# A change to a kernel

A Trainium2 kernel in raw Bass. Each change is traced through the code before it is run; then its result is given, and at the end why.

## The inputs

From the reference program:

~~~python
D_MODEL = 1024
BATCH = 1
SEQ = 256
DEPTH = 1
DEC_BATCH = 8
DEC_SEQ = 8
PAST_LEN = 1024
PAGE_SIZE = 128
HEAD_DIM = 64
NSA_HEADS = D_MODEL // 128
NSA_KV_GROUPS = 2
NSA_REP = NSA_HEADS // NSA_KV_GROUPS
CMP_BLOCK = 32
CMP_STRIDE = 16
CMP_HIDDEN = 2 * HEAD_DIM
SEL_BLOCK = 64
N_SEL = 16
WINDOW = 512
DIFF_HEADS = D_MODEL // 256
DIFF_DV = 2 * HEAD_DIM
ROT_DIM = HEAD_DIM // 4
ROPE_THETA = 500000.0
N_EXPERTS = 32
TOP_K = 4
D_FF = D_MODEL
SWIGLU_LIMIT = 7.0
SWIGLU_ALPHA = 1.702
RMS_EPS = 1e-5
Q_BLOCK = 128
SEL_Q_BLOCK = 32
EXPERT_BLOCK = 128
FORCE_BONUS = 1e4
SCALE = HEAD_DIM ** -0.5
Q_NSA_W = NSA_HEADS * HEAD_DIM
KV_NSA_W = 2 * NSA_KV_GROUPS * HEAD_DIM
GATE_NSA_W = 3 * NSA_HEADS
Q_DIFF_W = DIFF_HEADS * 2 * HEAD_DIM
V_DIFF_W = DIFF_HEADS * DIFF_DV
IN_COLS = Q_NSA_W + 3 * KV_NSA_W + GATE_NSA_W + 2 * Q_DIFF_W + V_DIFF_W + 2 * D_MODEL
kernel_name = 'nsa_diffattn_gated_moe_step'
~~~

The reference program's inputs, by name, type and shape:

~~~text
x_prompt: float32 [1, 256, 1024]
x_sample: float32 [8, 8, 1024]
cache_cmp_kv: float32 [1, 80, 128, 2, 2, 64]
cache_sel_kv: float32 [1, 80, 128, 2, 2, 64]
state_win_kv: float32 [1, 8, 512, 2, 2, 64]
cache_diff_k: float32 [1, 80, 128, 4, 2, 64]
cache_diff_v: float32 [1, 80, 128, 4, 128]
page_table: int32 [8, 8]
norm_mix: float32 [1, 1024]
w_in: float32 [1, 1024, 4888]
cmp_pe: float32 [1, 2, 32, 64]
w_cmp1: float32 [1, 2, 2048, 128]
w_cmp2: float32 [1, 2, 128, 64]
diff_lambda: float32 [1, 4, 64]
diff_subln: float32 [1, 128]
w_br_nsa: float32 [1, 512, 1024]
w_br_diff: float32 [1, 512, 1024]
w_out: float32 [1, 1024, 1024]
norm_ffn: float32 [1, 1024]
w_router: float32 [1, 1024, 32]
b_router: float32 [1, 32]
w_gate_up: float32 [1, 32, 1024, 2048]
b_gate_up: float32 [1, 32, 2048]
w_down: float32 [1, 32, 1024, 1024]
b_down: float32 [1, 32, 1024]
norm_final: float32 [1024]
~~~

## The kernel

This version passes the check below. Parts that the changes do not touch are left out, as marked.

~~~python
import numpy as np
import concourse.bass as bass
from concourse import mybir
from contextlib import ExitStack
F32 = mybir.dt.float32
BF16 = mybir.dt.bfloat16
I32 = mybir.dt.int32
U32 = mybir.dt.uint32
ALU = mybir.AluOpType
ACT = mybir.ActivationFunctionType
AX = mybir.AxisListType.X
SP, POOL = mybir.EngineType.SP, mybir.EngineType.Pool
D = 1024
KD = D // 128
SEQ = 256
NB, NT = 8, 8
NS = NB * NT
NTOK = SEQ + NS
ROWS = (128, 128, NS)
# ... lines 20 to 31 left out
NE, TOPK, DFF = 32, 4, 1024
# ... lines 33 to 39 left out
BS = 64
NBLK_OVER = 20
NBLK = NE + NBLK_OVER
# ... lines 43 to 94 left out
        at, where = 0, {}
# ... lines 96 to 100 left out
class Steps:
    def __init__(self, eng, own, primed=()):
        self.eng, self.default, self.base, self.last = eng, own, {}, None
        self.n = {s.name: 1 for s in primed}
    def __call__(self, ins, sem=None):
        sem = sem or self.default
        self.n[sem.name] = self.n.get(sem.name, 0) + 1
        ins.then_inc(sem, 1)
        self.last = (sem, self.n[sem.name])
    def own(self):
        sem, n = self.last
        self.eng.wait_ge(sem, self.base.get(sem.name, 0) + n)
    def enter(self, i, per, first=0):
# ... lines 114 to 121 left out
        self.base, self.last = {}, None
def build(nc, io, const_a, at_a, const_b, at_b):
    ctx = ExitStack()
    with ctx:
        sem = lambda name: ctx.enter_context(nc.semaphore(name))
        arena = ctx.enter_context(nc.sbuf_tensor("arena", [128, 53200], F32))
        PS = ctx.enter_context(nc.psum_tensor("PS", [128, 8 * 512], F32))
        def at(off, *dims):
            n = int(np.prod(dims))
            v = arena[:, off:off + n]
            if len(dims) == 2:
                return v.rearrange("p (a b) -> p a b", b=dims[1])
            if len(dims) == 3:
                return v.rearrange("p (a b c) -> p a b c", b=dims[1], c=dims[2])
            if len(dims) == 4:
                return v.rearrange("p (a b c d) -> p a b c d", b=dims[1], c=dims[2], d=dims[3])
            return v
        def bank(k, n=512, off=0):
            return PS[:, 512 * k + off:512 * k + off + n]
# ... lines 141 to 203 left out
        def load(eng, name, dst, src, **kw):
# ... lines 205 to 207 left out
            eng.dma_start(dst, src, **kw).then_inc(loaded[name][0], 16)
        def arrived(eng, name):
            eng.wait_ge(loaded[name][0], loaded[name][1])
# ... lines 211 to 259 left out
        def gates_stored(eng, n):
            eng.wait_ge(gate_stored[n % 2], sum(32 if gate_unit(m)[1] == 2 else 16 for m in range(n % 2, n + 1, 2)))
# ... lines 262 to 269 left out
        def out_done(eng, n, sems=tp_out):
            eng.wait_ge(sems[0], n // 2 + 1)
            if n >= 1:
                eng.wait_ge(sems[1], (n + 1) // 2)
# ... lines 274 to 313 left out
        def past(eng, s, n):
            eng.wait_ge(s, n + 1)
# ... lines 316 to 335 left out
        FIRST_KEYS = tuple(range(-NPAGE, 0))
# ... lines 337 to 342 left out
        def groups_out(e, i, n, final=False):
            first = sum(group_engine(m) == e for m in FIRST_KEYS)
# ... lines 345 to 348 left out
        def group_out(eng, i, name, final=False):
# ... lines 350 to 352 left out
        def l_out_done(eng, i, n, final=False):
# ... lines 354 to 363 left out
        def cmp_pages(eng, pages, i, b, these=range(NPAGE), first=False):
            cmp_d = io["cache_cmp_kv"][0].rearrange("n p c g d -> n p (c g d)")
            for pg in these:
                if pg % RUN == 0 and (b or not first):
                    eng.wait_ge(cmp_turned, i * 4 + (2 * b - 1 + pg // RUN) if not first else pg // RUN + 1)
                eng.dma_start(in_runs(cmp_raw, pg // RUN, pg % RUN),
                              cmp_d[bass.ds(pages[pg], 1)].rearrange("a (n r k) f -> (a r) n k f", r=4, k=RUN)).then_inc(cmp_in[pg // RUN], 16)
        def win_pages(eng, i):
            win_d = io["state_win_kv"][0].rearrange("n p c g d -> n p (c g d)")
            for b in range(2):
                eng.dma_start(win_raw[:, b], win_d[bass.ds(2 * i + b, 1)].rearrange("a (p r) n -> (a p) r n", r=RUN)).then_inc(win_in[b], 16)
# ... lines 375 to 409 left out
        def pool_attention(pool, st):
# ... lines 411 to 425 left out
            for n in range(12):
# ... lines 427 to 436 left out
                else:
                    for h in range(2):
                        pool.dma_start(gate_pre[0:NS, c0 + 256 * h:c0 + 256 * h + 256], gate_stage[n % 2][64 * h:64 * h + 64, 0:256]).then_inc(gate_stored[n % 2], 16)
# ... lines 440 to 649 left out
        def l_evac(eng, st, i, name, copy, final=False, n=None):
# ... lines 651 to 709 left out
        def act_attention(act, st):
# ... lines 711 to 715 left out
            def turn(i, final):
                def ev(*names):
                    for name in names:
                        if not (final and name[:2] == "nk"):
                            assert group_engine(group_at(name, final), final) == 0, name
                            l_evac(act, st, i, name, copy, final)
                def exp(k, turn_k, out, src, sums):
                    act.wait_ge(l_nmx, i * EXPS + turn_k)
                    st(nc.scalar.activation(out, src, ACT.Exp, bias=smx[:, k:k + 1], scale=SCALE, accum_out=sums), l_exp)
# ... lines 725 to 742 left out
                st(nc.scalar.activation(sqj, osq, ACT.Square, accum_out=lsum[:, 5:6]), l_sq)
# ... lines 744 to 763 left out
        def dve_attention(dve, st):
# ... lines 765 to 771 left out
            def turn(i, final):
                def ev(*names):
                    for name in names:
                        if not (final and name[:2] == "nk"):
                            assert group_engine(group_at(name, final), final) == 1, name
# ... lines 777 to 785 left out
                newd = const("newd", NB // 2, NS)[:, bass.ds(i, 1), :].rearrange("p a n -> p (a n)")
# ... lines 787 to 805 left out
                st(V.scalar_tensor_tensor(imp, imp, lcf[:, 5:6], const("blk"), ALU.is_equal, ALU.mult))
# ... lines 807 to 809 left out
                st(V.tensor_scalar(dropm, const("blk_of"), lcf[:, 6:7], NEG, ALU.is_equal, ALU.mult))
# ... lines 811 to 820 left out
                st(V.tensor_tensor(lhalf, const("half"), lcf[:, 3:4].to_broadcast([128, 2]), ALU.mult))
                past(dve, l_sc, i * SCORES + SC_NSA)
                st.own()
                newn = const("newn", NB // 2, NS)[:, bass.ds(i, 1), :].rearrange("p a n -> p (a n)")
# ... lines 825 to 828 left out
                st(V.tensor_tensor(old, old, drop.unsqueeze(2).to_broadcast([128, 16, 16, RUN]), ALU.add))
# ... lines 830 to 862 left out
                st(V.scalar_tensor_tensor(osm.rearrange("p (a d) -> p a d", a=2), pv_nsa[:, 2].unsqueeze(1).to_broadcast([128, 2, 64]), lcf[:, 0:1],
                                          onrm[:, 0:64].unsqueeze(1).to_broadcast([128, 2, 64]), ALU.mult, ALU.add), l_osm)
# ... lines 865 to 880 left out
        lgt = alloc(3)
        gsig = at(27136, 3, 2 * D)
        x5 = at(33280, 3, D)
        mT = at(36352, KD, NTOK)
        bias16 = at(24576, 1536).bitcast(BF16)
        CONST_B = 40448
# ... lines 887 to 899 stand in the diff
            nonlocal zo
            zo += int(np.prod(dims))
            assert zo <= 53200, zo
            return at(zo - int(np.prod(dims)), *dims)
# ... lines 904 to 911 stand in the diff
        etmp = at(zo - 24 * NE, NBLK_OVER, NE)
        dtmp_at = zo - 12 * NE
        pair_cmp = at(dtmp_at, 12, NBLK // 2 - 1)
        rank1, rk, nb = zalloc(3, NE), zalloc(128), zalloc(128)
        cc, ncol, nr, ovb = zalloc(1), zalloc(1), zalloc(NE), zalloc(NE + 1)
        qq, qa, qb_ = zalloc(3, NE), zalloc(3, NE), zalloc(3, NE)
        ebf, novp, dest = zalloc(NBLK), zalloc(1), zalloc(3, TOPK)
# ... lines 919 to 930 stand in the diff
        ones16, lower16, msk16 = (zalloc(n // 2).bitcast(BF16) for n in (128, 128, 3 * NE))
        def dispatch_const(name, *dims):
            off, n = at_b[name]
            return at(CONST_B + off, *(dims or (n,)))
        br_full, m_done, z_full, x2_done = (sem(n) for n in ("br_full", "m_done", "z_full", "x2_done"))
        m_tp, m_out = sem("m_tp"), [sem("m_out_act"), sem("m_out_dve")]
        sq_done, var5, root5, hn_ready = (sem(n) for n in ("sq_done", "var5", "root5", "hn_ready"))
        lg_full, gt_in, gt_exp, msk_ready, rk_full, nb_ready, ov_full = (
            sem(n) for n in ("lg_full", "gt_in", "gt_exp", "msk_ready", "rk_full", "nb_ready", "ov_full"))
        blocks_ready, hot_ready = sem("blocks_ready"), sem("hot_ready")
        gsig_ready = sem("gsig_ready")
        pool_clear, marks_ready = sem("pool_clear"), sem("marks_ready")
        bias_ready = sem("bias_ready")
# ... lines 944 to 950 stand in the diff
                             "a_tp", "a_out", "yb_full", "y_ready"))
        comb_full, comb_added, spread_ready = sem("comb_full"), sem("comb_added"), sem("spread_ready")
        sq8, var8, root8, out_ready, out_stored = (sem(n) for n in ("sq8", "var8", "root8", "out_ready", "out_stored"))
        dx, sum_ready = sem("dve_experts_own"), sem("sum_ready")
        primed += [x_tp, yb_full, a_out, a_ready, y_ready, spread_ready]
        comb = [PS[:, 512 * b:512 * b + 1024].rearrange("p (a n) -> p a n", n=512) for b in (6, 2)]
# ... lines 957 to 959 left out
        T_ORDER = (0, 2, 1)
# ... lines 961 to 971 left out
        def m_out_done(eng, n):
            eng.wait_ge(m_out[0], n // 2 + 1)
            if n >= 1:
                eng.wait_ge(m_out[1], (n + 1) // 2)
        wgu = io["w_gate_up"][0].rearrange("e (p k) n -> e p k n", k=KD)
        wdn = io["w_down"][0].rearrange("e (h p k) n -> e p h k n", h=2, k=4)
# ... lines 978 to 984 stand in the diff
            w_nsa = io["w_br_nsa"][0].rearrange("(g r d) n -> g d r n", g=2, r=4)
            w_dif = io["w_br_diff"][0].rearrange("(k p) n -> p k n", p=128)
            for c in range(2):
                sp.wait_ge(l_hid, 2 * PAIRS_OF_SEQ - 1 + c)
                for g in range(2):
                    load(sp, "br", br_n[64 * g:64 * g + 64, 2 * c:2 * c + 2], w_nsa[g, :, 2 * c:2 * c + 2])
                for k in (c, c + 2):
                    load(sp, "br", br_d[:, k], w_dif[:, k])
                if c == 0:
# ... lines 994 to 996 left out
                    load(sp, "gates0", gsig[0:ROWS[0], 0], gate_pre[0:ROWS[0], 0:2 * D])
            past(sp, l_sc, PAIRS_OF_SEQ * SCORES)
            for t in (1, 2):
                load(sp, f"gates{t}", gsig[0:ROWS[t], t], gate_pre[0:ROWS[t], 2 * D * t:2 * D * t + 2 * D])
# ... lines 1001 to 1004 left out
            load(sp, "late", gffn, io["norm_ffn"].rearrange("a (p k) -> p (a k)", k=KD))
            load(sp, "late", gffn_kp, io["norm_ffn"].rearrange("a (k p) -> p (a k)", p=128), allow_slow_non_contiguous=True)
            load(sp, "late", wr, io["w_router"][0].rearrange("(k p) e -> p k e", p=128))
            load(sp, "late", rb, io["b_router"].to_broadcast([128, NE]))
            load(sp, "late", nfin, io["norm_final"].rearrange("(a n) -> a n", a=1).to_broadcast([128, D]))
            for s in range(3):
                load(sp, "bias", b32[32 * s:32 * s + 32, 0:2 * D], io["b_gate_up"][0])
                load(sp, "bias", b32[32 * s:32 * s + 32, 2 * D:3 * D], io["b_down"][0])
            for t in range(3):
# ... lines 1014 to 1029 stand in the diff
                    sp.wait_ge(e_used, i * 12 + (c - 7))
                    gate_up_weights(sp, first, c)
                for h in range(2):
                    sp.wait_ge(e_used, i * 12 + (h - 9))
                    down_weights(sp, late, 1, h)
                for c in range(4):
                    sp.wait_ge(e_used, i * 12 + (c - 1))
                    gate_up_weights(sp, second, c)
                for h in range(2):
                    sp.wait_ge(e_used, i * 12 + (h - 3))
                    down_weights(sp, first, 0, h)
            for c in range(4):
                sp.wait_ge(e_used, 5 + c)
                gate_up_weights(sp, 2, c)
            for h in range(2):
                sp.wait_ge(e_used, 9 + h)
                down_weights(sp, 2, 0, h)
            for c in range(4):
                sp.wait_ge(e_used, 11 + c)
                gate_up_weights(sp, 3, c)
            def pair_weights_as_freed(i, first, second):
                for c in range(4):
                    sp.wait_ge(e_used, i * 12 + (c - 7))
                    gate_up_weights(sp, first, c)
                for h in range(2):
                    sp.wait_ge(e_used, i * 12 + (h - 3))
                    down_weights(sp, first, 0, h)
                for c in range(4):
                    sp.wait_ge(e_used, i * 12 + (c - 1))
                    gate_up_weights(sp, second, c)
            def second_down(i, second):
                for h in range(2):
                    sp.wait_ge(e_used, i * 12 + (h + 3))
# ... lines 1063 to 1077 left out
            for h, k0, k1, landed in ((0, 0, 2, down_in[1][0]), (0, 2, 4, end_in[0]), (1, 0, 2, down_in[1][1]), (1, 2, 3, end_in[1]), (1, 3, 4, end_in[2])):
                if k0 == 0:
                    sp.wait_ge(e_used, more * 12 + (6 * NE - 9 + h))
                sp.dma_start(down_w[1][h][:, k0:k1], expert_rows(wdn[last, :, h, k0:k1, :], last)).then_inc(landed, 16)
# ... lines 1082 to 1086 left out
        def pool_moe(pool, st):
# ... lines 1088 to 1090 left out
            def bias_rows(u, b):
                G.tensor_copy(bsel[u][0:96], b.to_broadcast([96, BS])).then_inc(bias_row[u], 1)
# ... lines 1093 to 1101 left out
        def pe_merge(pe):
            def tp(n, items):
                if n >= 2:
                    pe.wait_ge(m_out[n % 2], n // 2)
                for src, col in items:
                    r, c = src.shape[0], src.free_size()
                    last = nc.tensor.transpose(bank(n % 2)[0:c, col:col + r], src, ident[0:r, 0:r])
                last.then_inc(m_tp, 1)
# ... lines 1110 to 1118 left out
            def out_proj(v, ks=range(KD)):
                if 0 in ks:
                    m_out_done(pe, 2 * (v // 2) + 1)
                for k in ks:
                    for v2 in ((v,) if v < 4 else (4, 5)):
                        t, nh = V3[v2]
                        r, p = ROWS[t], 64 * (v2 - 4) if v2 > 4 else 0
                        last = nc.tensor.matmul(bank(Z_BANK[v])[p:p + r], mT[:, k, 128 * t:128 * t + r], w_out[:, k, 512 * nh:512 * nh + 512], start=(k == 0), stop=(k == KD - 1))
                if KD - 1 in ks:
                    last.then_inc(z_full, 1)
            def x2_t(t, half):
                j, r = T_ORDER.index(t), ROWS[t]
                pe.wait_ge(x2_done, 2 * j + (half + 1 if t == 1 else 2))
                tp(6 + 2 * j + half, [(x5[0:r, t, 128 * k:128 * k + 128], r * (k % 4)) for k in range(4 * half, 4 * half + 4)])
            def logits(t, half):
# ... lines 1134 to 1140 stand in the diff
            rank = lambda t: bank(3 if t % 2 else 2)[:, NE * t:NE * t + NE]
            def ranks(t, s):
                return nc.tensor.matmul(rank(t), (lower16 if s == t else ones16)[0:ROWS[s]], mask(s), start=(s == 0), stop=(s == t))
            def total(s):
                return nc.tensor.matmul(rank(3), ones16[0:ROWS[s]], mask(s), start=(s == 0), stop=(s == 1))
            def count(s):
                return nc.tensor.matmul(bank(3)[0:NE, 128:129], mask(s), ones16[0:ROWS[s], 0:1], start=(s == 0), stop=(s == 1))
            def first_pick(t, ks=range(KD)):
                pe.wait_ge(hn_ready, T_ORDER.index(t) + 1)
                pe.wait_ge(pick_ready, T_ORDER.index(t) + 1)
                for k in ks:
                    last = nc.tensor.matmul(bank(4 + k // 4)[:, 128 * (k % 4):128 * (k % 4) + 128], hn[t][0:ROWS[t], 128 * k:128 * k + 128], pick[0:ROWS[t], t],
# ... lines 1153 to 1188 left out
            out_proj(3, range(7, KD))
# ... lines 1190 to 1192 left out
            first_pick(0, range(4, KD))
# ... lines 1194 to 1196 left out
            for s in T_ORDER:
                ranks(1, s)
            for s in T_ORDER:
                total(s)
            for s in T_ORDER:
# ... lines 1202 to 1206 left out
                nc.tensor.matmul(bank(7)[:, 0:NE], nb[0:NE], dispatch_const("before")[0:NE], start=True, stop=True)
# ... lines 1208 to 1213 left out
            def picked(p):
                pe.wait_ge(pick_ready, p + 3)
                for t in range(3):
                    for h in range(2):
                        last = nc.tensor.matmul(bank(h), pick[0:ROWS[t], t], hn[t][0:ROWS[t], 512 * h:512 * h + 512], start=(t == 0), stop=(t == 2))
                last.then_inc(pick_full, 1)
            def rows_t(p):
                for k in range(KD):
                    if k % 4 == 0:
                        pe.wait_ge(hg_ready, p * 2 + (k // 4 - 1))
                    last = nc.tensor.transpose(bank(k // 4)[:, 128 * (k % 4):128 * (k % 4) + 128], hg[:, 128 * k:128 * k + 128], ident)
                last.then_inc(x_tp, 1)
            def slot_marks():
# ... lines 1227 to 1242 stand in the diff
                        between[k]()
                pe.wait_ge(bias_row[u], i + 1)
                for role in range(2):
                    for h in range(2):
                        last = nc.tensor.matmul(bank(2 + role + 2 * u)[64 * h:64 * h + 64], bsel[u][0:96, 0:BS],
                                                bias16[0:96, D * role + 512 * h:D * role + 512 * h + 512], start=False, stop=True)
# ... lines 1249 to 1254 left out
            def down(i, u, between=None, final=False):
                past(pe, a_out, i * 2 + (u + 1))
                for c in range(KD):
                    if c % 4 == 0:
                        pe.wait_ge(down_in[u][c // 4], i * 16 + (IN_BASE + 16))
                    if final and c in (2, 6, 7):
                        n = (2, 6, 7).index(c)
# ... lines 1262 to 1265 left out
                    if c % 4 == 3:
                        last.then_inc(e_used, 1)
                    if c == 3 and between:
                        between()
                for h in range(2):
                    last = nc.tensor.matmul(bank(6 + u)[64 * h:64 * h + 64], bsel[u][0:96, 0:BS], bias16[0:96, 2 * D + 512 * h:2 * D + 512 * h + 512],
# ... lines 1272 to 1321 left out
        def act_merge(act, st):
            A = nc.scalar.activation
            for v, (t, nh) in enumerate(V3):
# ... lines 1325 to 1327 left out
                st(A(gv, gv, ACT.Sigmoid), gsig_ready)
            nc.scalar.activation(ssf[:, 8:9], ident[:, 0:1], ACT.Sqrt)
            def evac(n, dst):
                r = dst.free_size() // 4
                act.wait_ge(m_tp, n + 1)
                st(A(dst, bank(0)[:, 0:4 * r].rearrange("p (k n) -> p k n", k=4), ACT.Copy), m_out[0])
# ... lines 1334 to 1347 stand in the diff
                square(t, x5[0:r, t, 512 * (t == 1):D], ssf[0:r, t:t + 1])
# ... lines 1349 to 1355 stand in the diff
            st(A(gt, gt, ACT.Exp), gt_exp)
            def picked_out(p):
                act.wait_ge(pick_full, p)
                past(act, x_tp, p)
                for h in range(2):
                    A(hg[:, 512 * h:512 * h + 512], bank(h), ACT.Copy).then_inc(hg_ready, 1)
            def sigmoid(i, u):
                act.wait_ge(g1_ready, i * 2 + (u + 1))
                A(sg1, g1, ACT.Sigmoid, scale=ALPHA).then_inc(sg_ready, 1)
            def acts_out(i, u):
                act.wait_ge(a_tp, i * 2 + (u + 1))
                if not isinstance(i, int):
                    past(act, yb_full, i * 2 + (u - 1))
                A(aT[u], bank(2 + 2 * u).rearrange("p (k n) -> p k n", k=4), ACT.Copy).then_inc(a_out, 1)
            def rows_y(i, u):
                past(act, yb_full, i * 2 + (u + 1))
                if u == 0 and not (isinstance(i, int) and i == 0):
                    act.wait_ge(comb_full, i * 3)
                A(ypair[64 * u:64 * u + 64, 0:512], bank(6 + u)[0:64], ACT.Copy)
                A(ypair[64 * u:64 * u + 64, 512:D], bank(6 + u)[64:128], ACT.Copy).then_inc(y_ready, 1)
            nc.scalar.activation(ssf[:, 8:9], ident[:, 0:1], ACT.Sigmoid)
            sigmoid(0, 0)
            act.wait_ge(m_tp, 13)
            st(A(slot_tg.rearrange("p q c -> p (q c)"), bank(7)[:, 0:NBLK], ACT.Copy), m_out[0])
# ... lines 1380 to 1401 left out
            nc.scalar.activation(ssf[:, 8:9], ident[:, 0:1], ACT.Sqrt)
            past(act, yb_full, end * 2 + 2)
            A(ypair[64:128, 0:512], bank(7)[0:64], ACT.Copy).then_inc(y_ready, 1)
            def square(k):
                act.wait_ge(sum_ready, k + 1)
                if k < 2:
                    t = LAST_TILES[k]
                    r = ROWS[t]
                    st(A(sqf[t][0:r], x5[0:r, t], ACT.Square, accum_out=ssf[0:r, t:t + 1]), sq8)
                else:
                    n0 = slice(512 * (k - 2), 512 * (k - 1))
                    st(A(sqf[1][:, n0], x5[:, 1, n0], ACT.Square, accum_out=ssf[:, 6:7] if k == 2 else ssf[:, 1:2]), sq8)
            def root(t):
                r = ROWS[t]
                act.wait_ge(var8, LAST_TILES.index(t) + 1)
                st(A(ssf[0:r, 3 + t:4 + t], ssf[0:r, 3 + t:4 + t], ACT.Sqrt), root8)
# ... lines 1418 to 1424 left out
        def dve_merge(dve, st):
            V = nc.vector
            def merge(v):
# ... lines 1428 to 1432 left out
                gd = gsig[0:r, t, D + 512 * nh:D + 512 * nh + 512]
# ... lines 1434 to 1437 left out
            def evac(n, dst):
                r = dst.free_size() // 4
                dve.wait_ge(m_tp, n + 1)
                st(V.tensor_copy(dst, bank(1)[:, 0:4 * r].rearrange("p (k n) -> p k n", k=4)), m_out[1])
            def merged_out(t):
                evac(2 * t + 1, mT[:, 4:8, 128 * t:128 * t + ROWS[t]])
# ... lines 1444 to 1465 left out
            st(V.tensor_tensor(wr, wr, gffn_kp.unsqueeze(2).to_broadcast([128, KD, NE]), ALU.mult))
            dve.wait_ge(pool_clear, 1)
            arrived(dve, "disp")
            st(V.memset(lg, 0.0))
# ... lines 1470 to 1473 left out
            st(V.tensor_scalar(ohb[0:96, 0:NE], dispatch_const("expert")[0:96], dispatch_const("pmod")[0:96], None, ALU.is_equal), hot_ready)
            st(V.memset(ohb[0:96, NBLK:NBLK + 2], 0.0))
            def residual(v):
                t, nh = V3[v]
                dve.wait_ge(z_full, Z_ORDER.index(min(v, 4)) + 1)
# ... lines 1479 to 1481 left out
            def rstd(t):
                s = ssf[0:ROWS[t], 3 + t:4 + t]
                if t == 1:
                    dve.wait_ge(sq_done, 3)
                    op(V.tensor_scalar, ssf[:, 6:7], ssf[:, 6:7], 1.0 / D, EPS, ALU.mult, ALU.add)
                    dve.wait_ge(sq_done, 4)
                    st(V.scalar_tensor_tensor(s, ssf[:, 1:2], 1.0 / D, ssf[:, 6:7], ALU.mult, ALU.add), var5)
                else:
                    dve.wait_ge(sq_done, T_ORDER.index(t) + 1)
                    st(V.tensor_scalar(s, ssf[0:ROWS[t], t:t + 1], 1.0 / D, EPS, ALU.mult, ALU.add), var5)
# ... lines 1492 to 1498 stand in the diff
                for t in tiles:
                    r = ROWS[t]
                    st(V.scalar_tensor_tensor(lg[0:r, t], bank(6)[0:r, NE * t:NE * t + NE], ssf[0:r, 3 + t:4 + t], rb[0:r], ALU.mult, ALU.add))
                for t in tiles:
                    st.own()
                    st(V.max(v8[:, t], lg[:, t]))
                for t in tiles:
                    st.own()
                    st(V.max_index(i8u[:, t], v8[:, t], lg[:, t]))
# ... lines 1508 to 1510 left out
                op(V.tensor_tensor, oh[:, ts], dispatch_const("expert").unsqueeze(1).unsqueeze(1).to_broadcast([128, n, TOPK, NE]),
                   i8f[:, ts].unsqueeze(3).to_broadcast([128, n, TOPK, NE]), ALU.is_equal)
                st(V.reduce_max(msk16.rearrange("p (t e) -> p t e", e=NE)[:, ts], oh[:, ts].rearrange("p t k e -> p t e k"), AX), msk_ready)
            slot1 = dispatch_const("token")[:, 1:BS + 1]
# ... lines 1515 to 1517 left out
            def first_rows(t, p):
                st(V.tensor_tensor(pick[:, t].rearrange("p (e s) -> p e s", e=2), slot1.unsqueeze(1).to_broadcast([128, 2, BS]),
                                   rank1[:, t, 2 * p:2 * p + 2].unsqueeze(2).to_broadcast([128, 2, BS]), ALU.is_equal), pick_ready if p == 0 or t == 2 else None)
# ... lines 1521 to 1542 left out
            st(V.tensor_tensor(gt, v8[:, :, 0:TOPK], v8[:, :, 0:1].to_broadcast([128, 3, TOPK]), ALU.subtract), gt_in)
# ... lines 1544 to 1547 left out
            def steps_over(out, src, ge):
                cmp = ALU.is_ge if ge else ALU.is_gt
                op(V.tensor_scalar, out, src, float(BS), None, cmp)
                for c in range(2, NTOK // BS if NTOK % BS == 0 else NTOK // BS + 1):
                    op(V.scalar_tensor_tensor, out, src, float(BS * c), out, cmp, ALU.add)
            steps_over(ncol[0:NE], cc[0:NE], False)
            st(V.tensor_copy(nb[0:NE], ncol[0:NE].to_broadcast([NE, 128])), nb_ready)
            def rows_out(st, u, b=0):
                x = PS[:, 512 * b:512 * b + 1024].rearrange("p (k n) -> p k n", k=KD)[:, :, BS * u:BS * u + BS]
                st(V.tensor_tensor(hTm[:, :, BS * u:BS * u + BS], x, gffn.unsqueeze(2).to_broadcast([128, KD, BS]), ALU.mult), x_out)
# ... lines 1558 to 1565 left out
            op(V.tensor_tensor, gt, gt, gts.unsqueeze(2).to_broadcast([128, 3, TOPK]), ALU.mult)
# ... lines 1567 to 1571 left out
            ovb3 = ovb[:, 0:NE].unsqueeze(1).to_broadcast([128, 3, NE])
            ex3 = dispatch_const("expert").unsqueeze(1).to_broadcast([128, 3, NE])
# ... lines 1574 to 1578 left out
            op(V.scalar_tensor_tensor, qb_, qq, -float(BS), rk3, ALU.mult, ALU.add)
            op(V.scalar_tensor_tensor, qa, qa, float(BS), qb_, ALU.mult, ALU.add)
            for t in range(3):
                op(V.tensor_tensor, dtmp[:, t], oh[:, t], qa[:, t].unsqueeze(1).to_broadcast([128, TOPK, NE]), ALU.mult)
            op(V.reduce_sum, dest.rearrange("p t k -> p (t k)"), dt12, AX)
            iota, dflat = dispatch_const("token")[:, 0:2 * BS], dest.rearrange("p t k -> p (t k)")
            def pick_rows(st, dm):
                for k in range(TOPK):
                    for t in range(3):
                        d = dm[:, TOPK * t + k:TOPK * t + k + 1]
                        st(V.scalar_tensor_tensor(pick[:, t], iota, d, pick[:, t], ALU.is_equal, ALU.add) if k else
                           V.tensor_scalar(pick[:, t], iota, d, None, ALU.is_equal), pick_ready if (k, t) == (TOPK - 1, 2) else None)
                    if k < TOPK - 1:
                        st.own()
            st(V.tensor_scalar(from_pair, dflat, float(2 * BS), None, ALU.subtract))
            pf, sf = pairn.unsqueeze(2), slotn.unsqueeze(2)
            op(V.tensor_tensor, pair_cmp, dflat.unsqueeze(2).to_broadcast([128, 12, NBLK // 2 - 1]),
# ... lines 1596 to 1602 stand in the diff
                st(V.tensor_scalar(pair_tg[:, TOPK * t:TOPK * t + TOPK, :, 0], at_pair[:, TOPK * t:TOPK * t + TOPK], dispatch_const("tokid")[:, t:t + 1], None, ALU.mult),
                   marks_ready if t == 2 else None)
            def next_pick(st, p):
                st(V.tensor_scalar(from_pair, from_pair, float(2 * BS), None, ALU.subtract))
                dve.wait_ge(pick_full, p - 1)
                st.own()
                pick_rows(st, from_pair)
            op(V.tensor_tensor, nr, nr, ovb[:, 0:NE], ALU.add)
            op(V.tensor_tensor, etmp, nr.unsqueeze(1).to_broadcast([128, NBLK_OVER, NE]), dispatch_const("over").unsqueeze(2).to_broadcast([128, NBLK_OVER, NE]), ALU.is_le)
            op(V.reduce_sum, ebf[:, NE:NBLK], etmp, AX)
            op(V.tensor_scalar, ebf[:, NE:NBLK], ebf[:, NE:NBLK], float(NE - 1), None, ALU.min)
            st(V.tensor_copy(ebi, ebf))
            op(V.tensor_scalar, ohb[0:96, NE:NBLK], ebf[0:96, NE:NBLK], dispatch_const("pmod")[0:96], None, ALU.is_equal)
# ... lines 1616 to 1621 left out
            def swiglu(i, u):
# ... lines 1623 to 1629 left out
                elif not isinstance(i, int):
# ... lines 1631 to 1633 left out
            def spread_gates(st, i):
                st(V.tensor_copy(cur_tg, slot_tg[:, bass.ds(i, 1), :].rearrange("p a c -> p (a c)")))
                st.own()
                st(V.tensor_scalar(spread, dispatch_const("token"), cur_tg[:, 0:1], cur_tg[:, 1:2], ALU.is_equal, ALU.mult), spread_ready)
# ... lines 1638 to 1640 left out
            def add_rows(t, c):
# ... lines 1642 to 1644 left out
                return [V.tensor_tensor(x5[0:NS, 2, 512 * h:512 * h + 512], x5[0:NS, 2, 512 * h:512 * h + 512], bank(c)[64 * h:64 * h + 64], ALU.add) for h in range(2)]
# ... lines 1646 to 1652 left out
            with dve.Fori(1, more + (NE // 2 - 1)) as i:
# ... lines 1654 to 1666 left out
                for h in range(2):
                    v = x5[0:NS, 2, 512 * h:512 * h + 512]
# ... lines 1669 to 1681 left out
            V.tensor_copy(ypair[64:128, 512:D], bank(7)[64:128]).then_inc(y_ready, 1)
            def variance(t):
                r = ROWS[t]
                sv = ssf[0:r, 3 + t:4 + t]
                if t == 1:
                    dve.wait_ge(sq8, 4)
                    st(V.scalar_tensor_tensor(sv, ssf[:, 1:2], 1.0 / D, ssf[:, 6:7], ALU.mult, ALU.add), var8)
                else:
                    dve.wait_ge(sq8, LAST_TILES.index(t) + 1)
                    st(V.tensor_scalar(sv, ssf[0:r, t:t + 1], 1.0 / D, EPS, ALU.mult, ALU.add), var8)
            def last_rstd(t):
                sv = ssf[0:ROWS[t], 3 + t:4 + t]
                dve.wait_ge(root8, LAST_TILES.index(t) + 1)
                st(V.reciprocal(sv, sv))
            def final_norm(t):
# ... lines 1697 to 1699 left out
                st(V.scalar_tensor_tensor(x5[0:r, t], x5[0:r, t], ssf[0:r, 3 + t:4 + t], nfin[0:r], ALU.mult, ALU.mult), out_ready)
# ... lines 1701 to 1715 left out
            st(V.tensor_scalar(ssf[:, 6:7], ssf[:, 6:7], 1.0 / D, EPS, ALU.mult, ALU.add))
# ... lines 1717 to 1721 left out
        def _(sp):
# ... lines 1723 to 1740 left out
            load(sp, "small", dl, io["diff_lambda"].rearrange("a m d -> a (m d)").to_broadcast([128, 256]))
# ... lines 1742 to 1757 left out
            sp.dma_start(gate_dram, gates[0:NS, 2, :]).then_inc(gate_rows, 16)
# ... lines 1759 to 1803 left out
        def _(pe):
# ... lines 1805 to 1902 left out
            def values(s):
# ... lines 1904 to 1912 left out
                else:
                    if t and kind == "sel":
                        pe.wait_ge(nsa_out, 1)
                    n, rows = stage_groups(s) // 2, min(128, unit_keys(2 * s))
# ... lines 1917 to 1933 left out
            for s in range(n + 1):
# ... lines 1935 to 1938 left out
                for g in GATE_FIRST[s]:
                    if s - 2 in DIF:
                        pe.wait_ge(dif_out, DIF.index(s - 2) + 1)
# ... lines 1942 to 1959 left out
        def projection_out(eng, st, q, which, copy):
            for s in range(2):
                j = PAIRS[q][s]
                eng.wait_ge(pj_full, 5 * (q % 3) + 2 * s + which + 1)
                place(copy, st, j, which, bank(proj_bank(q, 2 * s + which)), 128, which)
            eng.wait_ge(pj_full, 5 * (q % 3) + 5)
# ... lines 1966 to 2007 left out
        def prompt_evac(eng, st, s, which, copy):
            if s >= 1:
                eng.wait_ge(pv_full, s)
            rows = min(128, unit_keys(2 * s))
            for j in range(stage_groups(s)):
                n = G_STAGE[s] + j
                if n % 2 == which:
                    eng.wait_ge(tp_full, n + 1)
# ... lines 2016 to 2022 left out
        def _(act):
# ... lines 2024 to 2065 left out
            for n in range(15):
# ... lines 2067 to 2072 left out
                if n == QK_HID + 4:
                    act.wait_ge(ph_full, 2)
                    act.wait_ge(pool_own, 9)
                    for c in range(2):
                        rows = slice(64 * c, 64 * c + PWIN)
# ... lines 2078 to 2093 left out
            def exps(u):
# ... lines 2095 to 2098 left out
                for m in range(4):
                    st(nc.scalar.activation(x[:, m], p[:, m], ACT.Exp, bias=nmx[:, u % 2, m:m + 1], scale=SCALE,
                                            accum_out=sm[:, u % 4, m:m + 1]), e_ready if m == 3 else None)
# ... lines 2102 to 2291 left out
def kernel(**inputs):
# ... lines 2293 to 2297 left out
    const_a, at_a, const_b, at_b = shape_constants()
    arrays, io = {}, {}
    for name in _INS:
        a = _np.ascontiguousarray(inputs[name])
        arrays["in_" + name] = a
        io[name] = nc.dram_tensor("in_" + name, a.shape, _mybir.dt.from_np(a.dtype), kind="ExternalInput").ap()
    for name, a in (("const_a", const_a), ("const_b", const_b)):
        arrays["in_" + name] = a
        io[name] = nc.dram_tensor("in_" + name, a.shape, _mybir.dt.from_np(a.dtype), kind="ExternalInput").ap()
    for name, shape in _OUTS:
        io[name] = nc.dram_tensor("out_" + name, shape, F32, kind="ExternalOutput").ap()
# ... lines 2309 to 2311 left out
~~~

## The check

Each version is built for the chip and then run in the instruction-level simulator with its race detector on. The run must end, and the outputs must be finite and agree with the reference within bounds. A version can fail by a data race, a semaphore race, a deadlock, NaN or inf, wrong values, a read of memory that it has not written, or a refusal by the build. The simulator fills memory that was never written with NaN and refuses most reads of bytes that still belong to an earlier tile.

## Change 1, to the kernel above

~~~diff
--- before.py
+++ after.py
@@ -887,13 +887,13 @@
         cstb = at(CONST_B, const_b.shape[1])
         br_n, br_d = at(10240, 4, D), at(14336, 4, D)
         w_out = at(0, KD, D)
-        hn, x2T = [at(o2, D) for o2 in (32256, 46536, 47560)], at(27648, KD, NTOK)
+        hn, x2T = [at(o2, D) for o2 in (32256, 46536, 47560)], [at(26112, KD, 128), at(39424, KD, 128), at(38912, KD, NS)]
         hg, hTm = at(31232, D), at(26112, KD, 2 * BS)
         g1, sg1, u1, av = (at(27136 + 512 * k, 512) for k in range(4))
         aT = [at(29184 + 512 * u, 4, 128) for u in range(2)]
         ypair = at(30208, D)
         sqf = [at(D * t, D) for t in range(3)]
-        gu_w = at(8192, KD, 2 * D)
+        gu_w, gu_first = at(8192, KD, 2 * D), at(27136, 2, 2 * D)
         down_w = [[at(o2, 4, D) for o2 in places] for places in ((0, 4096), (36352, 42440))]
         zo = 42440
         def zalloc(*dims):
@@ -904,8 +904,10 @@
         b32, r32 = zalloc(3 * D), zalloc(3 * D)
         mid16 = b32[:, 0:1536].bitcast(BF16)
         nfin = zalloc(D)
-        wr, rb, gffn, gffn_kp = zalloc(KD, NE), zalloc(NE), zalloc(KD), zalloc(KD)
-        lg, v8, i8 = zalloc(3, NE), zalloc(3, 8), zalloc(3, 8)
+        gffn, gffn_kp = zalloc(KD), zalloc(KD)
+        at_pair = at(zo, 12, NBLK // 2)
+        wr, rb, lg = zalloc(KD, NE), zalloc(NE), zalloc(3, NE)
+        v8, i8 = zalloc(3, 8), zalloc(3, 8)
         i8u = i8.bitcast(U32)
         i8f, gt, gts = zalloc(3, TOPK), zalloc(3, TOPK), zalloc(3)
         oh, dtmp = zalloc(3, TOPK, NE), zalloc(3, TOPK, NE)
@@ -919,12 +921,13 @@
         ebi, novi = zalloc(NBLK).bitcast(I32), zalloc(1).bitcast(I32)
         ohb = zalloc(NBLK // 2 + 1).bitcast(BF16)
         bsel = [zalloc(BS // 2).bitcast(BF16) for _ in range(2)]
-        ssf, sq5 = zalloc(9), at(30208, D)
+        ssf, sq5 = zalloc(9), at(31232, D)
         pad = zalloc(4)
         pairn, slotn = zalloc(3 * TOPK), zalloc(3 * TOPK)
         slot_tg, cur_tg = zalloc(NBLK // 2, 2), zalloc(2)
         spread = zalloc(NTOK)
-        at_slot, at_pair = at(29184, 12, 2 * BS), at(30720, 12, NBLK // 2)
+        at_slot = [at(31232, 8, 2 * BS), at(CONST_B + const_b.shape[1], 4, 2 * BS)]
+        assert CONST_B + const_b.shape[1] + 8 * BS <= 41800
         zero16 = at(dtmp_at, 256).bitcast(BF16)[0:32]
         pair_tg = zalloc(12 * NBLK).rearrange("p (a q c) -> p a q c", a=12, c=2)
         pick, from_pair = at(41800, 3, 2 * BS), zalloc(12)
@@ -944,7 +947,7 @@
         pick_ready, pick_full, hg_ready = sem("pick_ready"), sem("pick_full"), sem("hg_ready")
         gu_in, down_in, IN_BASE = place_in[0:4], (sel_in[0:2], sel_in[2:4]), 64 * PAIRS_OF_SEQ
         end_in, END_BASE = (*win_in, dk_in[0]), (16 * PAIRS_OF_SEQ, 16 * PAIRS_OF_SEQ, 128 * PAIRS_OF_SEQ)
-        e_used = sem("e_used")
+        e_used, first_in = sem("e_used"), [sem(f"first_in{c}") for c in range(4)]
         bias_row = [sem(f"bias_row{u}") for u in range(2)]
         x_tp, x_out, gu_full, g1_ready, sg_ready, a_ready, a_tp, a_out, yb_full, y_ready = (
             sem(n) for n in ("x_tp", "x_out", "gu_full", "g1_ready", "sg_ready", "a_ready",
@@ -978,7 +981,7 @@
         def expert_rows(src, e):
             return src if isinstance(e, int) else src.rearrange("a p k n -> (a p) k n")
         def gate_up_weights(eng, e, c):
-            eng.dma_start(gu_w[:, 2 * c:2 * c + 2, :], expert_rows(wgu[e, :, 2 * c:2 * c + 2, :], e)).then_inc(gu_in[c], 16)
+            eng.dma_start(gu_w[:, (2 * c + 6) % KD:(2 * c + 6) % KD + 2, :], expert_rows(wgu[e, :, 2 * c:2 * c + 2, :], e)).then_inc(gu_in[c], 16)
         def down_weights(eng, e, u, h):
             eng.dma_start(down_w[u][h], expert_rows(wdn[e, :, h, :, :], e)).then_inc(down_in[u][h], 16)
         def sync_merge(sp):
@@ -1014,16 +1017,20 @@
                 load(sp, "late", x5[0:ROWS[t], t, :], x_rows[t])
             sp.wait_ge(br_full, 5)
             load(sp, "disp", cstb, io["const_b"])
-            for c in range(4):
-                gate_up_weights(sp, 0, c)
+            for c in range(3):
+                sp.dma_start(gu_w[:, 2 * c:2 * c + 2, :], wgu[0, :, 2 * c:2 * c + 2, :]).then_inc(first_in[c], 16)
+            sp.wait_ge(m_tp, 4)
+            sp.dma_start(gu_first, wgu[0, :, 6:8, :]).then_inc(first_in[3], 16)
+            gate_up_weights(sp, 1, 0)
             sp.wait_ge(bias_ready, 1)
             down_weights(sp, 1, 1, 1)
             sp.wait_ge(z_full, 5)
             for h in range(2):
                 down_weights(sp, 0, 0, h)
+            sp.wait_ge(lg_full, 3)
             down_weights(sp, 1, 1, 0)
-            for c in range(4):
-                sp.wait_ge(e_used, c + 1)
+            for c in range(1, 4):
+                sp.wait_ge(e_used, c)
                 gate_up_weights(sp, 1, c)
             def pair_weights(i, first, late, second):
                 for c in range(4):
@@ -1134,7 +1141,7 @@
                 j, r = T_ORDER.index(t), ROWS[t]
                 pe.wait_ge(m_out[half], 4 + j)
                 for k in range(4 * half, 4 * half + 4):
-                    last = nc.tensor.matmul(bank(6)[0:r, NE * t:NE * t + NE], x2T[:, k, 128 * t:128 * t + r], wr[:, k, :], start=(k == 0), stop=(k == KD - 1))
+                    last = nc.tensor.matmul(bank(6)[0:r, NE * t:NE * t + NE], x2T[t][:, k], wr[:, k, :], start=(k == 0), stop=(k == KD - 1))
                 if half:
                     last.then_inc(lg_full, 1)
             mask = lambda t: msk16[0:ROWS[t], NE * t:NE * t + NE]
@@ -1227,16 +1234,20 @@
                 pe.wait_ge(marks_ready, 1)
                 for a in range(12):
                     r = ROWS[a // TOPK]
-                    last = nc.tensor.matmul(bank(7)[:, 0:NBLK], at_slot[0:r, a], pair_tg[0:r, a].rearrange("p q c -> p (q c)"), start=(a == 0), stop=(a == 11))
+                    last = nc.tensor.matmul(bank(7)[:, 0:NBLK], at_slot[a // 8][0:r, a % 8], pair_tg[0:r, a].rearrange("p q c -> p (q c)"), start=(a == 0), stop=(a == 11))
                 last.then_inc(m_tp, 1)
             def gate_up(i, u, between={}):
+                first = isinstance(i, int) and i == 0 and u == 0
                 for k in range(KD):
-                    if k % 2 == 0:
-                        pe.wait_ge(gu_in[k // 2], i * 32 + 16 * (u + 1))
+                    if k % 2 == 0 and first:
+                        pe.wait_ge(first_in[k // 2], 16)
+                    elif k % 2 == 0:
+                        pe.wait_ge(gu_in[k // 2], i * 32 + 16 * u)
+                    rows = gu_w[:, (k + 6) % KD] if not first else gu_w[:, k] if k < 6 else gu_first[:, k - 6]
                     for role in range(2):
                         for h in range(2):
                             last = nc.tensor.matmul(bank(2 + role + 2 * u)[64 * h:64 * h + 64], hTm[:, k, BS * u:BS * u + BS],
-                                                    gu_w[:, k, D * role + 512 * h:D * role + 512 * h + 512], start=(k == 0), stop=False)
+                                                    rows[:, D * role + 512 * h:D * role + 512 * h + 512], start=(k == 0), stop=False)
                     if k % 2:
                         last.then_inc(e_used, 1)
                     if k in between:
@@ -1334,14 +1345,14 @@
             for t in range(3):
                 evac(2 * t, mT[:, 0:4, 128 * t:128 * t + ROWS[t]])
             def square(t, x, to):
-                st(A(at(30208, x.free_size())[0:ROWS[t]], x, ACT.Square, accum_out=to), sq_done)
+                st(A(sq5[0:ROWS[t], 0:x.free_size()], x, ACT.Square, accum_out=to), sq_done)
             for j, t in enumerate(T_ORDER):
                 r = ROWS[t]
                 if t == 1:
                     act.wait_ge(x2_done, 5)
                     st.own()
                     square(t, x5[0:r, t, 0:512], ssf[0:r, 6:7])
-                    evac(6 + 2 * j, x2T[:, 0:4, 128 * t:128 * t + r])
+                    evac(6 + 2 * j, x2T[t][:, 0:4])
                 act.wait_ge(x2_done, 2 * j + 2)
                 if j:
                     st.own()
@@ -1349,7 +1360,7 @@
                 act.wait_ge(var5, 2 * j + 1)
                 st(A(ssf[0:r, 3 + t:4 + t], ssf[0:r, 3 + t:4 + t], ACT.Sqrt), root5)
                 if t != 1:
-                    evac(6 + 2 * j, x2T[:, 0:4, 128 * t:128 * t + r])
+                    evac(6 + 2 * j, x2T[t][:, 0:4])
                 act.wait_ge(var5, 2 * j + 2)
                 st(A(hn[t][0:r].rearrange("p (k q) -> p k q", k=KD), x5[0:r, t].rearrange("p (q k) -> p k q", k=KD), ACT.Copy, scale=ssf[0:r, 3 + t:4 + t]), hn_ready)
             act.wait_ge(gt_in, 1)
@@ -1492,7 +1503,7 @@
                 dve.wait_ge(root5, T_ORDER.index(t) + 1)
                 st(V.reciprocal(s, s), var5)
             def x2_out(t):
-                evac(7 + 2 * T_ORDER.index(t), x2T[:, 4:8, 128 * t:128 * t + ROWS[t]])
+                evac(7 + 2 * T_ORDER.index(t), x2T[t][:, 4:8])
             def chosen(tiles):
                 dve.wait_ge(lg_full, len(tiles) if 0 in tiles else 3)
                 st.own()
@@ -1596,7 +1607,9 @@
                dispatch_const("pair128").unsqueeze(1).to_broadcast([128, 12, NBLK // 2 - 1]), ALU.is_ge)
             op(V.reduce_sum, pairn, pair_cmp, AX)
             op(V.scalar_tensor_tensor, slotn, pairn, -float(2 * BS), dflat, ALU.mult, ALU.add)
-            st(V.tensor_tensor(at_slot, iota.unsqueeze(1).to_broadcast([128, 12, 2 * BS]), sf.to_broadcast([128, 12, 2 * BS]), ALU.is_equal))
+            for a0, marks in zip((0, 8), at_slot):
+                n = marks.shape[1]
+                st(V.tensor_tensor(marks, iota.unsqueeze(1).to_broadcast([128, n, 2 * BS]), sf[:, a0:a0 + n].to_broadcast([128, n, 2 * BS]), ALU.is_equal))
             op(V.tensor_tensor, at_pair, dispatch_const("pair").unsqueeze(1).to_broadcast([128, 12, NBLK // 2]), pf.to_broadcast([128, 12, NBLK // 2]), ALU.is_equal)
             st(V.tensor_tensor(pair_tg[:, :, :, 1], at_pair, gt.rearrange("p t k -> p (t k)").unsqueeze(2).to_broadcast([128, 12, NBLK // 2]), ALU.mult))
             for t in range(3):
~~~

### Trace

**Step 1, the hunks in order.**
- Buffers: `x2T` splits into [0] at 26112..27136, [1] at 39424..40448 and [2] at 38912..39424. `gu_first` is new at 27136..31232.
- Small allocations: `gffn`, `gffn_kp` come first; `at_pair` overlays `wr`, `rb` and the start of `lg`.
- `sq5` moves from 30208 to 31232. `at_slot` splits into 8 rows at 31232 and 4 rows after `const_b`, with an assert.
- Semaphores: four `first_in` are added.
- `gate_up_weights`: chunk c lands at rows (2c+6)%8.
- `sync_merge`: expert 0 goes through `first_in`; chunk 3 waits `m_tp` 4; expert 1 chunk 0 goes early; `down_weights(sp, 1, 1, 0)` waits `lg_full` 3; the remaining chunks wait `e_used` c.
- PE: `logits` indexing, `slot_marks` indexing, `gate_up` rows and waits.
- ACT and DVE: `square`, the `x2T` evacuations, and `at_slot` built by two instructions.

**Step 2, placement of the gate/up rows.** `gu_w` is 8192..24576. Chunks 0, 1, 2 of expert 0 fill rows 0..5 and chunk 3 fills `gu_first`. For expert 1, c=0 gives row 6, c=1 gives 8%8=0, c=2 gives 2, c=3 gives 4. The reader takes `gu_w[:, (k + 6) % KD]`: k=0,1 read rows 6,7; k=2 reads 0; k=7 reads 5. These match. For the first expert, k=6,7 read `gu_first[:, 0]` and `[:, 1]`, holding `wgu[0, :, 6:8, :]`. The data match.

**Step 3, are rows overwritten before use?** Expert 1 chunk 1 lands on rows 0,1, which held expert 0 chunk 0. The guard is `e_used` 1, raised after k=1 of the first `gate_up`. Chunk 2 waits 2 and chunk 3 waits 3, for rows 2,3 and 4,5. Chunk 0 lands on rows 6,7, which expert 0 never uses; the old version also loaded them right after `br_full` 5. Expert 2 chunk c waits 5+c, when expert 1 has used the same chunk in the same rows. From there the placement is constant, so the loop's thresholds keep their meaning.

**Step 4, arrival counts.** Expert 0 no longer adds to `gu_in`. Expert 1 makes it 16, expert 2 makes it 32, expert 3 makes it 48. The waits are `i * 32 + 16 * u`: (0,1) gives 16, (1,0) gives 32, (1,1) gives 48. A middle pair i=8 gives 256 and 272, for experts 16 and 17. The last regular pair i=15 gives 480 and 496, for experts 30 and 31. Each wait needs every load so far on that semaphore, so no partial increment of a later DMA can satisfy it: the next load of chunk c is issued only after its use. `first_in` is used once each, to 16.

**Step 5, does `gu_first` hit live gates?** It covers 27136..31232, exactly `gsig[:, 0]` and `gsig[:, 1]`. The DMA waits `m_tp` 4, so transposes n=0..3 have completed. `evac(2 * t, ...)` and `evac(2 * t + 1, ...)` show that these are tiles 0 and 1. A transpose follows its merge, so the DVE reads of those gates are past. Later writers inside the range are g1, sg1, u1, av (27136..29184), `aT` (29184) and `ypair` (30208). All follow `gu_full` of the first expert, hence k=7's read. Old `x2T`, `sq5`, `at_slot` and `at_pair` sat here and have all moved. The inner lines of `merge` are left out, so a temporary for tile 2 in this range cannot be excluded.

**Step 6, the new `sq5`.** 31232..32256 is the first half of `gsig[:, 2]`, which may hold tile 2's merged row. The first square follows `x2_done` 2. ACT itself has passed `evac(4)`, meaning `m_tp` 5, but transpose 5 reads the second half of tile 2. DVE's `merged_out(2)` waits `m_tp` 6. If it precedes the residuals in DVE order, `x2_done` carries that ordering. The calls lie in lines left out, but `residual` is defined only after the merge section, which makes this the likely order. `hn[0]` starts at 32256, just past it.

**Step 7, the new `x2T`.** `x2T[0]` is `hTm`'s range. DVE writes `hTm` only after first picks of all tiles, which need `chosen` after `lg_full` 3, so the logits reads are complete. `x2T[2]` begins at 38912, where `mT` ends (36352+2560). `x2T[1]` ends at 40448, where the constants begin. Both lie in `down_w[1][0]`, and that load now waits `lg_full` 3. Shapes: `free_size()//4` of `x2T[2][:, 0:4]` is 64, of the others 128, matching the transposes; `x2T[t][:, k]` gives M=64 or 128.

**Step 8, `at_slot`.** Part 0 is 31232..32256, shared with `sq5` and `hg`. DVE has waited all four `sq_done` before building it. Does ACT write `hg` before PE has read it? ACT waits `m_tp` 13 for `slot_tg`: 12 transposes plus the marks. The printed order has no `picked_out` call before that wait, so it closes there. Part 1 takes 512 words and the assert bounds it by 41800, where `pick` starts; `const_b` may be up to 840 words. The token (320), expert, before, pair and over tables come to under 500, leaving room for others not shown. Indices a=0..7 and 8..11 map to `at_slot[a // 8]`, `a % 8`. `marks_ready` rises later on the same in-order DVE.

**Step 9, `at_pair`.** 12*26 = 312 words cover `wr` (256), `rb` (32) and 24 of `lg`. PE's last `wr` read precedes `lg_full` 3. `rb` and `lg` are read by DVE in `chosen`; gates come from `v8`. The sum of allocations is unchanged, so `dtmp_at` and the overlays hold.

**Step 10, new waits and deadlock.** SP waits `m_tp` 4 after issuing br, gates, late, bias and disp loads; the transposes need none of the later ones. `lg_full` 3 needs `wr`, x5 and w_out, none of which is printed after that point. `e_used` 1 needs `first_in[0]`, issued early. `e_used` 4 needs `first_in[3]`, issued before any `e_used` wait. No cycle appears. Four more semaphores count against the 256 on the core, of which some are reserved; the total cannot be formed.

**Step 11, weighing.** Counts, placement and shapes agree everywhere printed. The riskiest new access is ACT's `sq5` write over tile 2's gates, closed by `merged_out`'s `dve.wait_ge(m_tp, n + 1)` ahead of the residuals, if the omitted calls stand as expected. Next comes an unseen user of 27136..31232 or of the gap after the constants, which would show as a race or as wrong values. The forecast is a pass.

Verdict before the run: it passes the check (chance of passing: 79 in 100).

### Result

The version passed the check. It also gave the right result on a Trainium2 chip.

## Why change 1 passed

A near version failed with a semaphore race:

~~~text
SemaphoreRace: SP (I-706) increments semaphore 144:place_in1 from 16 to 32 and is not ordered after PE (I-3951)'s wait for it >= 16, which can be met by SP (I-693) (incremented it to 16) and also by this update: on hardware the wait may pass after either.
~~~

From that version to this one:

~~~diff
--- before.py
+++ after.py
@@ -948,5 +948,5 @@
         gu_in, down_in, IN_BASE = place_in[0:4], (sel_in[0:2], sel_in[2:4]), 64 * PAIRS_OF_SEQ
         end_in, END_BASE = (*win_in, dk_in[0]), (16 * PAIRS_OF_SEQ, 16 * PAIRS_OF_SEQ, 128 * PAIRS_OF_SEQ)
-        e_used, second_in = sem("e_used"), sem("second_in")
+        e_used, first_in = sem("e_used"), [sem(f"first_in{c}") for c in range(4)]
         bias_row = [sem(f"bias_row{u}") for u in range(2)]
         x_tp, x_out, gu_full, g1_ready, sg_ready, a_ready, a_tp, a_out, yb_full, y_ready = (
@@ -1019,8 +1019,8 @@
             load(sp, "disp", cstb, io["const_b"])
             for c in range(3):
-                sp.dma_start(gu_w[:, 2 * c:2 * c + 2, :], wgu[0, :, 2 * c:2 * c + 2, :]).then_inc(gu_in[c], 16)
+                sp.dma_start(gu_w[:, 2 * c:2 * c + 2, :], wgu[0, :, 2 * c:2 * c + 2, :]).then_inc(first_in[c], 16)
             sp.wait_ge(m_tp, 4)
-            sp.dma_start(gu_first, wgu[0, :, 6:8, :]).then_inc(gu_in[3], 16)
-            sp.dma_start(gu_w[:, 6:8, :], wgu[1, :, 0:2, :]).then_inc(second_in, 16)
+            sp.dma_start(gu_first, wgu[0, :, 6:8, :]).then_inc(first_in[3], 16)
+            gate_up_weights(sp, 1, 0)
             sp.wait_ge(bias_ready, 1)
             down_weights(sp, 1, 1, 1)
@@ -1238,11 +1238,11 @@
                 last.then_inc(m_tp, 1)
             def gate_up(i, u, between={}):
-                first = isinstance(i, int) and i == 0
+                first = isinstance(i, int) and i == 0 and u == 0
                 for k in range(KD):
-                    if k == 0 and not (first and u == 0):
-                        pe.wait_ge(*((second_in, 16) if first else (gu_in[0], i * 32 + 16 * u)))
+                    if k % 2 == 0 and first:
+                        pe.wait_ge(first_in[k // 2], 16)
                     elif k % 2 == 0:
-                        pe.wait_ge(gu_in[k // 2], i * 32 + 16 * (u + 1))
-                    rows = gu_w[:, (k + 6) % KD] if u or not first else gu_w[:, k] if k < 6 else gu_first[:, k - 6]
+                        pe.wait_ge(gu_in[k // 2], i * 32 + 16 * u)
+                    rows = gu_w[:, (k + 6) % KD] if not first else gu_w[:, k] if k < 6 else gu_first[:, k - 6]
                     for role in range(2):
                         for h in range(2):
~~~

The riskiest place is the arrival count of gate/up chunks. Since chunks of expert 1 now land one place over, SP issues chunk c of expert 1 after only `sp.wait_ge(e_used, c)`. For c=1 that is `e_used` 1, raised by PE at k=1, before PE's chunk-1 wait at k=2.

In the near version expert 0's chunk 1 also counted on `gu_in[1]`: 0 to 16 for expert 0, 16 to 32 for expert 1. PE's first wait there was `i * 32 + 16 * (u + 1)` = 16, and nothing put the second load after it or after the first load's arrival. That fits the message: I-706 raises place_in1 from 16 to 32, unordered after I-3951's wait for 16, which I-693 meets. That place_in1 is `gu_in[1]` is likely, from `gu_in = place_in[0:4]`.

Here `.then_inc(first_in[c], 16)` and `pe.wait_ge(first_in[k // 2], 16)` give expert 0 its own semaphores. `gu_in[1]` then goes 0 to 16 for expert 1. Its rise to 32 waits for `e_used` 6, which follows expert 1's use of chunk 1.

The rule comes from the message. The DMA page gives the same ground: two DMAs in flight on one semaphore can fill each other's count.

The trace in hindsight. The forecast was right. Step 4 decided it: separate `first_in`, and "the next load of chunk c is issued only after its use" on `gu_in`. Recounted, the thresholds 16, 32, 48, then 256 and 272, 480 and 496 hold for the experts named. Step 4 does not remark that expert 1's chunk 1 is released before PE's k=2 wait and is not ordered after the arrival of expert 0's chunk 1 either, which is why the separate semaphores are needed; step 11 ranks `sq5` highest instead.

Steps 5 and 6 rested on left-out merge lines and call order, step 8 on a guessed constant size below the 840 words, step 10 on an unformed semaphore total. The clean run settles these for the simulator, and the chip gave the right result.

To carry over. When a change lets a load be issued one consumer step earlier, check whether its semaphore is still awaited at a lower count by the previous load's reader; if so, and the new load is not ordered after the previous load's arrival either, the two loads need separate semaphores or such an order.
